# A change to a kernel

A Trainium2 kernel in raw Bass. Each change is traced through the code before it is run; then its result is given, and at the end why.

## The inputs

From the reference program:

~~~python
D_MODEL = 1024
BATCH = 1
SEQ = 1024
DEPTH = 2
DEC_BATCH = 8
DEC_SEQ = 1
PAST_LEN = 8192
PAGE_SIZE = 128
D_LRU = D_MODEL // 2
LRU_HEADS = 8
LRU_HD = D_LRU // LRU_HEADS
LRU_C = 8.0
CONV_W = 4
RET_HEADS = 4
RET_DK = D_MODEL // 16
RET_DV = 2 * RET_DK
D_RET = RET_HEADS * RET_DV
ROPE_BASE = 10000.0
SSD_HD = 64
D_SSD = D_MODEL // 2
SSD_HEADS = D_SSD // SSD_HD
SSD_GROUPS = 2
SSD_DSTATE = 128
SSD_CONV_DIM = D_SSD + 2 * SSD_GROUPS * SSD_DSTATE
D_MIX = D_LRU + D_RET + D_SSD
IN_SIZES = (D_LRU, D_LRU, RET_HEADS * RET_DK, RET_HEADS * RET_DK, D_RET, D_RET, D_SSD, SSD_CONV_DIM, SSD_HEADS)
D_IN = 2 * D_LRU + 2 * RET_HEADS * RET_DK + 2 * D_RET + D_SSD + SSD_CONV_DIM + SSD_HEADS
CHUNK = 128
D_FF = 128 * ((8 * D_MODEL // 3 + 127) // 128)
FFN_CONV_W = 3
EPS = 1e-6
kernel_name = 'hybrid_lru_retention_ssd_convffn_step'
~~~

The reference program's inputs, by name, type and shape:

~~~text
x_prompt: float32 [1, 1024, 1024]
x_sample: float32 [8, 1, 1024]
state_lru_conv: float32 [2, 8, 3, 512]
state_lru_h: float32 [2, 8, 512]
state_ret: float32 [2, 8, 4, 64, 128]
state_ssd_conv: float32 [2, 8, 3, 1024]
state_ssd: float32 [2, 8, 8, 64, 128]
state_ffn_conv: float32 [2, 8, 2, 2816]
norm_mix_g: float32 [2, 1024]
w_in: float32 [2, 1024, 4104]
lru_conv_w: float32 [2, 4, 512]
lru_conv_b: float32 [2, 512]
lru_wr: float32 [2, 8, 64, 64]
lru_br: float32 [2, 512]
lru_wi: float32 [2, 8, 64, 64]
lru_bi: float32 [2, 512]
lru_lambda: float32 [2, 512]
ret_norm_g: float32 [2, 4, 128]
ssd_conv_w: float32 [2, 4, 1024]
ssd_conv_b: float32 [2, 1024]
ssd_dt_bias: float32 [2, 8]
ssd_a_log: float32 [2, 8]
ssd_d: float32 [2, 8]
ssd_norm_g: float32 [2, 512]
w_out: float32 [2, 1536, 1024]
norm_ffn_g: float32 [2, 1024]
ffn_w_up: float32 [2, 1024, 5632]
ffn_conv_w: float32 [2, 3, 2816]
ffn_conv_b: float32 [2, 2816]
ffn_w_down: float32 [2, 2816, 1024]
norm_final_g: float32 [1024]
~~~

## The kernel

This version passes the check below. Parts that the changes do not touch are left out, as marked.

~~~python
from contextlib import ExitStack
import numpy as np
import concourse.bass as bass
from concourse import mybir
ALU = mybir.AluOpType
ACT = mybir.ActivationFunctionType
F32 = mybir.dt.float32
F32R = mybir.dt.float32r
AX_X = mybir.AxisListType.X
P = 128
D_MODEL, SEQ, DEPTH, DEC = 1024, 1024, 2, 8
PAST_LEN = 8192
T = SEQ + DEC
NG = 3
TG = T // NG
KD = D_MODEL // P
CHUNK = 128
NCH = SEQ // CHUNK
# ... lines 19 to 25 left out
EPS = 1e-6
# ... lines 27 to 32 left out
FIRST_ENTRIES, PER_BLOCK, LAST_ENTRIES = 8, 18, 22
# ... lines 34 to 91 left out
    for ms, points in zip(DURING, POINTS):
# ... lines 93 to 95 left out
        at, upto, done = {}, 0.0, 0.0
# ... lines 97 to 110 left out
        for point, _ in points:
# ... lines 112 to 119 left out
LOOPED = FB - 2
ENTRIES = FIRST_ENTRIES + PER_BLOCK * LOOPED + LAST_ENTRIES
PIECES = FIRST_ENTRIES + 22 * LOOPED + 26
DOWNS = KD * LOOPED + 12
# ... lines 124 to 129 left out
        self.nc, self.ctx, self.before = nc, ctx, before
        self.sems, self.count, self.at, self.delta = {}, {}, {}, {}
        self.loops, self.turns = [], {}
    def sem(self, kind):
        if kind not in self.sems:
            self.sems[kind] = self.ctx.enter_context(self.nc.semaphore(kind))
        return self.sems[kind]
    def on(self, kind, key=None, n=1):
        self.count[kind] = self.count.get(kind, 0) + n
        self.at[kind, key] = (self.count[kind], [x for x, _ in self.loops])
        return self.sem(kind), n
    def loop(self, name, turns, var):
        return _Loop(self, name, turns, var)
    def value(self, kind, key, last=False):
        src = self.before or self
        if (kind, key) not in src.at:
# ... lines 146 to 154 left out
    def after(self, kind, key=None):
        return self.sem(kind), self.value(kind, key)
class Line:
    def __init__(self, sg, kind):
        self.sg, self.kind, self.n = sg, kind, 0
    def step(self):
        self.n += 1
        return self.sg.on(self.kind, self.n)
    def last(self):
        return self.sg.after(self.kind, self.n)
def pick(tile, base, blk, stride, off, n=1):
    if isinstance(blk, int):
        at = base + blk * stride + off
# ... lines 168 to 185 left out
def build(nc, io, ctx, before):
    sg = Signals(nc, ctx, before)
    def sb(name, shape, dt=F32):
        return ctx.enter_context(nc.sbuf_tensor("sb_" + name, shape, dt))
    x = sb("x", [P, KD, T])
    w_raw = sb("w_raw", [P, 2, 1024])
    w_hi = sb("w_hi", [P, 2, 1024], F32R)
    w_lo = sb("w_lo", [P, 2, 1024], F32R)
# ... lines 194 to 197 left out
    rstd = sb("rstd", [P, T])
    raw = sb("raw", [P, 2, T + 3])
    par = sb("par", [P, NPAR])
    gains = sb("gains", [P, (2 * DEPTH + 1) * KD])
    ident = sb("ident", [P, P])[:]
    ones = sb("ones", [P, P])
    gf = sb("gf", [P, KD])
    small = sb("small", [P, 64])
    rt = sb("rt", [P, NCH + 1])
# ... lines 207 to 212 stand in the diff
        pt = mx("pt", [P, 6, T])
        h_hi = mx("h_hi", [P, KD, T], F32R)
        ch = mx("ch", [P, 3584])
        ev = mx("ev", [P, 2, T])
# ... lines 217 to 226 left out
    fpt = sb("fpt", [P, 2, T])
    rawx = sb("rawx", [P, 1024])
    wsum = sb("wsum", [P, 512])
    tab = sb("tab", [P, T])
    ps = ctx.enter_context(nc.psum_tensor("ps", [P, 8, 512], F32))
# ... lines 232 to 261 left out
    def g3(ap):
        return ap.rearrange("p (g n) -> p g n", g=NG)
# ... lines 264 to 268 left out
    M0 = 2
    LAST_IN = RING["in", INS[-1], NG - 1]
    def xt(u):
        return pt[:, 2:4, :] if u in (2, 4) else xt2[:]
    def values_ready(u):
        r = RING["in", TILE0[UNITS[u]] + 3, NG - 1]
        return sg.after(f"p_free{r % NB}", r)
    def Y(u):
        if u == 4:
            return h_hi[:, KD - 2:KD, :], h_lo[:, KD - 2:KD, :]
# ... lines 279 to 284 stand in the diff
        return ap.rearrange("p (g n) -> p g n", g=2)
    def pair_bank(b):
# ... lines 287 to 291 left out
    def w_place(t, e):
        r = e % 3
        return t[:, r // 2, 512 * (r % 2):512 * (r % 2) + 512]
# ... lines 295 to 300 left out
        sem, n = sg.sem(f"f_raw{f % 3}"), 16 * (f // 3 + 1)
# ... lines 302 to 308 left out
    def seen(kind, layer, b, n, ahead=0):
        per, first, step = STEPS[kind]
# ... lines 311 to 318 left out
    def d_freed(layer, b, n):
        if isinstance(b, int):
            return sg.sem("d_free"), layer * DOWNS + (b * KD + n + M0)
        return sg.sem("d_free"), layer * DOWNS + b * KD + (n + M0)
# ... lines 323 to 330 left out
    def h_cols(t, k, g):
        at = (I1 if k < 4 else I2) * 4 * H + (k % 4) * H
        if g == 0:
            return flat(t)[:, at:at + TG]
        if g == 2:
            return flat(t)[:, at + 4 * H + 2 * TG - H:at + 5 * H]
        step = 4 * H - TG
        return flat(t)[:, at + TG:at + TG + 2 * step].rearrange("p (a n) -> p a n", a=2)[:, :, 0:TG // 2]
    def h_row(t, k):
        i = I1 if k < 4 else I2
        return t[:, i:i + 2, k % 4, :]
    y2_hi = p_hi[:, I7].rearrange("p k n -> p (k n)").rearrange("p (j n) -> p j n", j=2)
# ... lines 343 to 351 stand in the diff
    block = ctx.enter_context(nc.Block())
    @block.sync
    def _(sp):
        def step():
            sp.sem_inc(sg.sem("sync_steps"), 1)
        sp.dma_start(w_raw[:, 0, :], io["w"][0]).then_inc(sg.sem("w_raw0"), 16)
        sp.dma_start(gains[:], io["gains"]).then_inc(*sg.on("gains_loaded", None, 16))
# ... lines 359 to 362 left out
        sp.dma_start(ident, io["con"][:, 0:P]).then_inc(*sg.on("ident_loaded", None, 16))
# ... lines 364 to 367 left out
        with sp.Fori(0, DEPTH) as layer, sg.loop("layer", DEPTH, layer):
# ... lines 369 to 374 left out
            def more(upto):
                while fill[0] < min(upto, MIXS):
                    weights(fill[0])
# ... lines 378 to 386 stand in the diff
                step()
                sp.dma_start(io["proj"][i], ev[:, EV[i], :]).then_inc(*sg.on(f"ev_stored{EV[i]}", i, 16))
# ... lines 389 to 614 left out
            sp.dma_start(w_raw[:, 1, :], io["w"][layer * SLOTS + (SLOTS + 1)]).then_inc(sg.sem("w_raw1"), 16)
            for j in range(2):
                sp.wait_ge(sg.sem(f"ffn_stored{j}"), layer * (16 * FB) + 16 * FB)
# ... lines 618 to 628 stand in the diff
        for kind in ("old_rows", "small_stored", "rows_stored", "ffn_stored0", "ffn_stored1", "y_stored0", "y_stored1"):
            sp.wait_ge(sg.sem(kind), (before or sg).count.get(kind, 16))
            step()
    @block.gpsimd
    def _(pool):
        pool.wait_ge(*sg.after("ones_ready"))
        pool.nop().then_inc(sg.sem("w_split_done"), FREE)
        def hi_of(o, a, cols):
            nc.gpsimd.tensor_tensor(o, a, ones[:, 0:1].to_broadcast([P, cols]), ALU.mult).then_inc(sg.sem("w_hi_done"), 1)
# ... lines 638 to 640 left out
        with pool.Fori(0, DEPTH) as layer, sg.loop("layer", DEPTH, layer):
            with pool.Fori(0, PAIRS - 1) as i, sg.loop("split", PAIRS - 1, i):
                for q in range(2):
# ... lines 644 to 647 left out
                    lo_of(w_lo[:, q, :], w_raw[:, q, :], w_hi[:, q, :]).then_inc(sg.sem("w_split_done"), 1)
            def lo(b, e, src):
                r = e if b is None else e + 2
                pool.wait_ge(*seen("f_hi", layer, b, e + 1))
                lo_of(w_place(w_lo, r), src, w_place(w_hi, r)).then_inc(sg.sem("f_lo"), 1)
            def los_done(b, e):
                pool.wait_ge(*seen("f_lo", layer, b, e))
            def sums_done(b, n):
# ... lines 656 to 693 left out
            def split_half(q, h, n):
# ... lines 695 to 697 left out
                return lo_of(w_lo[:, q, s], w_raw[:, q, s], w_hi[:, q, s])
# ... lines 699 to 701 left out
            pool.wait_ge(*seen("f_done", layer, LOOPED, turn(19)))
            split_half(0, 0, 2)
            pool.wait_ge(*seen("f_done", layer, LOOPED, turn(20)))
# ... lines 705 to 710 stand in the diff
        behind = []
        def weights_done():
            if behind:
                q, r = behind.pop()
                pe.wait_ge(*sg.after("p_ready", r))
                pe.nop().then_inc(sg.sem(f"w_used{q}"), 1)
        def three(o, wh, wl, ah, al, first, last):
            mm(o, wh, ah, start=first, stop=False)
            mm(o, wh, al, start=False, stop=False)
            return mm(o, wl, ah, start=False, stop=last)
# ... lines 721 to 724 left out
        def bank(r):
# ... lines 726 to 730 left out
        def in_piece(p):
            _, i, g = p
# ... lines 733 to 744 left out
        def out_piece(p):
            _, u, mo, g = p
# ... lines 747 to 753 left out
            yh, yl = Y(u)
# ... lines 755 to 761 left out
        def first_out_pieces(u, pieces):
# ... lines 763 to 766 left out
            yh, yl = Y(u)
# ... lines 768 to 782 left out
        def fin_piece(p):
            _, mo, g = p
# ... lines 785 to 789 left out
            for k in range(4):
                yh, yl = Y(4 + k // 2)
# ... lines 792 to 805 left out
        def token_sums(key, freed=None):
            for c in range(NCH + 1):
                s = slice(c * CHUNK, min((c + 1) * CHUNK, T))
                ins = mm(ps[0:s.stop - s.start, 7, c:c + 1], rstd[:, s], ones[:, 0:1], start=True, stop=True)
                if c == 0 and freed:
                    ins.then_inc(sg.sem(freed), 1)
            ins.then_inc(*sg.on("tok_sum", key))
# ... lines 813 to 873 left out
        def decode_s(u):
            for w in range(2):
                for h in range(4):
                    v = tok[0:8, w, 56 + 4 * u + h:57 + 4 * u + h].to_broadcast([8, 64])
                    c0, r0 = 256 + 16 * w + 8 * (h // 2), 64 * (h % 2)
# ... lines 879 to 929 left out
        def gates(u, j):
            pe.wait_ge(*sg.after("conv_done", (u, j)))
            for g in range(NG):
# ... lines 933 to 937 left out
                else:
                    pe.wait_ge(*sg.after("sig", (u - 1, 2 * NG + n - 2)))
# ... lines 940 to 947 left out
        for _ in range(20):
            mm(ps[:, 3, 0:128], ones[:], ones[:], start=True, stop=True)
        with pe.Fori(0, DEPTH) as layer, sg.loop("layer", DEPTH, layer):
            def tile_k(bank0, q, k, last):
                w = slice(k * P, (k + 1) * P)
                return three_wide(ps[:, bank0:bank0 + 3, :], w_hi[:, q, w], w_lo[:, q, w], h_hi[:, k, :], h_lo[:, k, :],
                                  k == 0, last)
            slot_ready(0)
            pe.wait_ge(sg.sem("d_free"), layer * DOWNS + (M0 - 1))
            for k in range(5):
                pe.wait_ge(sg.sem("h_split"), layer * KD + (k + 1))
                tile_k(4, 0, k, False)
            slot_ready(1)
# ... lines 961 to 979 stand in the diff
                for g, (c0, n) in enumerate(DT):
# ... lines 981 to 990 stand in the diff
            for c in range(NCH + 1):
                g, n = c // 3, min(CHUNK, T - c * CHUNK)
                q = slice(32 * g, 32 * g + 8)
                o = ps[0:n, 4 + g, 8 * (c % 3):8 * (c % 3) + 8]
                ins = mm(o, dtT[q, c % 3 * CHUNK:c % 3 * CHUNK + n], ident[q, 32 * g:32 * g + 8], start=True, stop=True)
# ... lines 996 to 998 left out
            for u in range(2):
                at = PLAN[u]
                if u == 1:
                    pe.wait_ge(*sg.after("da_ready"))
                    pe.wait_ge(*sg.after("sig", (0, 2 * NG - 1)))
                    mm(ps[:, 7, 128:192], C("causal", 0, 128), tok[:, 1, 0:64], start=True, stop=True)
                    mm(ps[:, 7, 192:256], ones[:], tok[:, 1, 0:64], start=True, stop=True).then_inc(*sg.on("cum_done"))
                run(at["pre"])
                if u == 1:
                    pe.wait_ge(*sg.after("cum_copied"))
                    mm(ps[0:64, 6, 0:128], tok[:, 2, 0:64], ident, start=True, stop=True).then_inc(*sg.on("cumT_done"))
# ... lines 1010 to 1034 left out
            def entry_ready(b, e):
                pe.wait_ge(*seen("f_lo", layer, b, e + 1))
            def product(b, bank0, e, panel):
                r = e + 2
                wh, wl = w_place(w_hi, r), w_place(w_lo, r)
# ... lines 1040 to 1046 left out
                ins.then_inc(sg.sem("f_done"), 1)
            def plain_tile(j):
# ... lines 1049 to 1051 left out
                for k in range(KD):
# ... lines 1053 to 1063 left out
                    if k % 4 == 3:
                        ins.then_inc(sg.sem("f_done"), 1)
                    if j == 1 and k == 3:
                        spread_rstd("ffn")
            def up_pair(b, pair):
# ... lines 1069 to 1073 left out
                else:
                    pe.wait_ge(*d_freed(layer, b, -1))
# ... lines 1076 to 1079 left out
                else:
                    pe.wait_ge(*seen("f_ev", layer, b, 0))
                    pe.wait_ge(*d_freed(layer, b, 0))
# ... lines 1083 to 1094 left out
            def down_piece(b, p, e, at, ys):
                if p < 2:
                    pe.wait_ge(*seen("f_ev", layer, b, 13 + p))
                else:
                    pe.wait_ge(*d_freed(layer, b, p - 1))
                wh, wl = w_place(w_hi, e + 2), w_place(w_lo, e + 2)
                n = 2 * len(ys)
                for k in range(n):
                    w = slice((at + k) * P, (at + k + 1) * P)
# ... lines 1104 to 1109 stand in the diff
                pe.wait_ge(*sg.after(f"p_free{b_}", last))
            token_sums("ffn")
            for j in range(1, 4):
                plain_tile(j)
            with pe.Fori(0, LOOPED) as b, sg.loop("ffn", LOOPED, b):
# ... lines 1115 to 1117 left out
                for p in range(KD):
                    if p % 2 == 0:
                        entry_ready(b, 14 + p // 2)
                    down_piece(b, p, 14 + p // 2, 2 * (p % 2), [Yf(False)])
# ... lines 1122 to 1124 left out
            for p in range(KD):
                if p == 4:
                    pe.wait_ge(*seen("f_split", layer, LOOPED, 2))
# ... lines 1128 to 1153 stand in the diff
        line = Line(sg, "act_line")
        def gain(m, g):
            return gains[:, g * KD + m:g * KD + m + 1] if isinstance(g, int) else gains[:, bass.ds(g * KD + m, 1)]
        def square(m, key):
            if m >= 2:
                act.wait_ge(*sg.after("sq_used", (key, m - 2)))
# ... lines 1160 to 1169 stand in the diff
            af(rt[:], rt[:], ACT.Sqrt).then_inc(*sg.on("tok_root", key))
        def root_table(u):
            af(small[:, 8 + u:9 + u], ones[:, 0:1], ACT.Sqrt)
        def y_free(u):
            if u == 4:
                act.wait_ge(*sg.after("p_ready", LAST_IN))
            elif u == 5:
                act.wait_ge(*sg.after("p_ready", RING["out", 3, KD - 1, NG - 1]))
            elif u > 0:
                act.wait_ge(*sg.after("p_ready", RING["out", u - 1, KD - 1, NG - 1]))
# ... lines 1180 to 1190 left out
        def tap_s(u, j):
# ... lines 1192 to 1196 left out
            af(tile, raw[:, j % 2, 3:T + 3], ACT.Identity, bias=A("ssd_b", t),
               scale=A("ssd_w", 4 * t + 3)).then_inc(*sg.on("tap", (u, j)))
        def tap_l(u, j):
            t = 2 * u + j
            act.wait_ge(*sg.after(f"raw_loaded{j}", (u, j)))
            af(pt[:, XC[u] + j, :], raw[:, j, 3:T + 3], ACT.Identity, bias=A("lru_b", t),
               scale=A("lru_w", 4 * t + 3)).then_inc(*sg.on("tap", (u, j)))
# ... lines 1204 to 1242 left out
        def widen_values(u):
            act.wait_ge(*sg.after("rope_done", u))
            act.wait_ge(*values_ready(u))
            for h in range(2):
                wide = raw[:, 1, 0:1024].rearrange("p (b h n) -> p b h n", b=DEC, h=2)[:, :, h, :]
# ... lines 1248 to 1257 left out
        def tail(u):
            act.wait_ge(*sg.after("sy_ready", u))
            if u < 4:
                act.wait_ge(*line.last())
                af(junk[0:8, :], ps[0:8, 6, 0:256], ACT.Square, accum_out=ss[0:8, 8:9]).then_inc(*sg.on("ss_done", u))
# ... lines 1263 to 1270 left out
            af(rr[:, 0:n], rr[:, 0:n], ACT.Sqrt).then_inc(*sg.on("rr_root", u))
# ... lines 1272 to 1275 left out
            yh, _ = Y(u)
# ... lines 1277 to 1282 left out
            for j in range(2):
                act.wait_ge(*sg.after("turned", (u, j)))
                af(yh[:, j, 0:SEQ].rearrange("p (a n) -> p a n", a=2), ps[:, 4 + 2 * j:6 + 2 * j, :], ACT.Identity,
                   scale=g[:, j:j + 1]).then_inc(*sg.on("y_hi", (u, j)))
# ... lines 1287 to 1295 left out
        af(rgc[:, 0, 0:1], ones[:, 0:1], ACT.Square)
        act.wait_ge(sg.sem("w_raw0"), 16)
        af(w_hi[:, 0, :], w_raw[:, 0, :], ACT.Identity).then_inc(*sg.on("first_hi", 0))
        act.wait_ge(*sg.after("gains_loaded"))
        for m in range(KD):
            if m == 5:
# ... lines 1302 to 1311 stand in the diff
            af(rgc[:, :, 1], rgc[:, :, 0], ACT.Exp, scale=-1.0).then_inc(*sg.on("lam_exp"))
# ... lines 1313 to 1323 stand in the diff
                q = slice(32 * g, 32 * g + 8)
                ins = af(dtT[q, 0:n], ps[q, 3, 0:n], ACT.Identity)
            ins.then_inc(*sg.on("dt_taken"))
            act.wait_ge(*sg.after("tok_spread", "mix"))
            af(rstd[:, 512:1024], ps[:, 3, :], ACT.Identity).then_inc(*sg.on("rstd_half"))
# ... lines 1329 to 1333 left out
            af(tok[:, 3, :], tok[:, 3, :], ACT.Exp, scale=-1.0).then_inc(*sg.on("dt_exp"))
            for u in range(2):
                if u == 1:
# ... lines 1337 to 1343 left out
                    af(tok[0:64, 3:5, 0:64], ps[0:64, 6, 0:128].rearrange("p (a n) -> p a n", a=2),
                       ACT.Identity).then_inc(*sg.on("cumT_ready"))
                    act.wait_ge(*sg.after("small_stored", (0, 1)))
                    act.wait_ge(*sg.after("y_split", 0))
                for j in range(2):
                    t = 2 * u + j
                    for g in range(NG):
# ... lines 1351 to 1354 left out
                        af(pt[:, 4 + j, gc(g)], ps[:, b0 + 1, 0:TG], ACT.Sigmoid,
                           bias=A("bi", t)).then_inc(*sg.on("sig", (u, n)))
# ... lines 1357 to 1359 left out
                act.wait_ge(*sg.after("sig", (u, 2 * NG - 1)))
                for j in range(2):
                    t = 2 * u + j
                    af((T0, T1)[j], pt[:, RG[u] + j, :], ACT.Tanh, scale=rgc[:, t, 3:4]).then_inc(*sg.on("tanh", (u, j)))
                    act.wait_ge(*sg.after("tanh", (u, j)))
                    af(pt[:, RG[u] + j, :], pt[:, RG[u] + j, :], ACT.Exp,
                       scale=rgc[:, t, 4:5]).then_inc(*sg.on("r_exp", (u, j)))
                    act.wait_ge(*sg.after("r_exp", (u, j)))
                    act.wait_ge(*sg.after("gated", (u, j)))
                    af(pt[:, XC[u] + j, :], pt[:, RG[u] + j, :], ACT.Square).then_inc(*sg.on("r_square", (u, j)))
# ... lines 1370 to 1428 left out
            def hi_row(m):
                af(h_row(p_hi, m), x[:, m, :].rearrange("p (a n) -> p a n", a=2), ACT.Identity,
                   scale=gf[:, m:m + 1]).then_inc(*sg.on("pn_hi", ("h", m)))
# ... lines 1432 to 1503 left out
            def tap(b, blk, tag, j):
                act.wait_ge(*seen("f_gate", layer, b, j + 1))
                wt = A_dyn(blk, j)
                af(fpt[:, j, :], raw[:, j, 2:T + 2], ACT.Identity, bias=wt[3],
                   scale=wt[2]).then_inc(*sg.on("ffn_tap", (tag, j)))
# ... lines 1509 to 1532 left out
            def next_block(b):
                for e in range(3):
                    hi(b, e, 1)
                act.wait_ge(*seen("f_done", layer, b, 0, 1))
# ... lines 1537 to 1554 left out
            act.wait_ge(*seen("f_done", layer, None, 1))
# ... lines 1556 to 1576 left out
            def next_tile(m):
                act.wait_ge(*d_freed(layer, LOOPED, 5 + m))
                refresh(m, layer * 2 + 2, "next")
            next_tile(0)
            hi(LOOPED, 19)
            next_tile(1)
            next_tile(2)
# ... lines 1584 to 1592 stand in the diff
        line = Line(sg, "dve_line")
        stt = v.scalar_tensor_tensor
        def add_square(m, key):
            dve.wait_ge(*sg.after("sq_tile", (key, m)))
            if m == 0:
                v.tensor_copy(rstd[:], ev[:, 0, :]).then_inc(*sg.on("sq_used", (key, 0)))
# ... lines 1599 to 1604 stand in the diff
        def part(m, g, key):
            dve.wait_ge(*sg.after("h_hi", (key, m)))
            gp = gains[:, bass.ds(g * KD + m, 1)] if not isinstance(g, int) else gains[:, g * KD + m:g * KD + m + 1]
            stt(h_lo[:, m, :], x[:, m, :], gp, h_hi[:, m, :].bitcast(F32),
                ALU.mult, ALU.subtract).then_inc(sg.sem("h_split"), 1)
        def token_norm(key, sums):
            dve.wait_ge(*sg.after("tok_sum", key))
            v.tensor_scalar(rt[:, 0:NCH], sums[:, 0:NCH], 1.0 / D_MODEL, EPS, ALU.mult, ALU.add)
            v.tensor_scalar(rt[0:DEC, NCH:NCH + 1], sums[0:DEC, NCH:NCH + 1], 1.0 / D_MODEL, EPS, ALU.mult,
                            ALU.add).then_inc(*sg.on("tok_ms", key))
            dve.wait_ge(*sg.after("tok_root", key))
            v.reciprocal(rt[:], rt[:]).then_inc(*sg.on("tok_rstd", key))
        def take_rstd():
            dve.wait_ge(*sg.after("tok_spread", "mix"))
            v.tensor_copy(rstd[:, 0:512], ps[:, 7, :])
            dve.wait_ge(*sg.after("rstd_half"))
            v.tensor_copy(rstd[:, SEQ:T], ps[:, 4, 400:408]).then_inc(*sg.on("rstd_ready", "mix"))
            dve.wait_ge(*sg.after("rstd_ready", "mix"))
        def evict(p):
# ... lines 1624 to 1626 left out
            if p[0] == "in":
                _, i, g = p
# ... lines 1629 to 1637 left out
                v.tensor_tensor(into, o, rstd[:, gc(g)], ALU.mult).then_inc(*sg.on(f"p_free{r % NB}", r))
            else:
                mo, g = p[-2:]
                v.tensor_tensor(x[:, mo, gc(g)], o, x[:, mo, gc(g)], ALU.add).then_inc(*sg.on(f"p_free{r % NB}", r))
# ... lines 1642 to 1671 left out
        def rope_cos(u, j):
# ... lines 1673 to 1679 left out
            stt(raw[:, j, 0:T], raw[:, j, 0:T], sc, T1, ALU.mult, ALU.mult)
        def rope_sin(u, j):
            sc = 1.0 if j == 0 else RET_DK ** -0.5
            stt(pt[:, j, :], pt[:, j, :], sc, T0, ALU.mult, ALU.mult).then_inc(*line.step())
        def rope_sum(u, j):
            dve.wait_ge(*line.last())
            ins = v.tensor_tensor(pt[:, j, :], pt[:, j, :], raw[:, j, 0:T], ALU.add)
# ... lines 1687 to 1694 stand in the diff
            rope_sum(u, j)
        def masked_queries(u):
            v.memset(qm, 0.0).then_inc(*line.step())
            dve.wait_ge(*line.last())
            for h in range(2):
                q = slice(64 * h, 64 * h + 64)
# ... lines 1701 to 1833 left out
        def tail(u):
# ... lines 1835 to 1844 left out
            v.tensor_scalar(rr[:, 0:n], ss[:, 0:n], 1.0 / w, EPS, ALU.mult, ALU.add).then_inc(*sg.on("rr_ms", u))
            dve.wait_ge(*sg.after("rr_root", u))
            v.reciprocal(rr[:, 0:n], rr[:, 0:n]).then_inc(*line.step())
# ... lines 1848 to 1852 left out
            for j in range(2):
# ... lines 1854 to 1858 left out
                v.tensor_tensor(o, o, ro.unsqueeze(2).to_broadcast([P, NCH, 128]), ALU.mult).then_inc(*sg.on("scaled", (u, j)))
# ... lines 1860 to 1864 left out
            yh, yl = Y(u)
# ... lines 1866 to 1884 left out
            if u == 4:
                pre = PLAN[5]["pre"]
                run(pre[:2])
                rope_sin(5, 1)
                run(pre[2:4])
# ... lines 1890 to 1895 stand in the diff
        v.nop().then_inc(sg.sem("d_free"), M0)
        v.nop().then_inc(sg.sem("par_free"), FREE)
        def first_lo(q):
# ... lines 1899 to 1902 left out
            v.tensor_tensor(w_lo[:, q, :], w_raw[:, q, :], w_hi[:, q, :].bitcast(F32),
                            ALU.subtract).then_inc(sg.sem("w_split_done"), 1)
        first_lo(0)
        dve.wait_ge(*sg.after("gains_loaded"))
        for m in range(KD):
# ... lines 1908 to 1921 stand in the diff
                                 gains[:, bass.ds(layer * (2 * KD), KD)].unsqueeze(2).to_broadcast([P, KD, SSD_H]),
                                 ALU.mult).then_inc(*sg.on("wdt_ready"))
            for kind, tiles in (("ssd", 8), ("lru", 4)):
                pv = A(kind + "_prev", 0, 24 * tiles).rearrange("p (t k b) -> p t k b", t=tiles, k=3)
                w = A(kind + "_w", 0, 4 * tiles).rearrange("p (t f) -> p t f", f=4)[:, :, 0:3]
                v.tensor_tensor(pv, pv, w.unsqueeze(3).to_broadcast([P, tiles, 3, DEC]), ALU.mult).then_inc(*line.step())
# ... lines 1928 to 1930 left out
            def log1p(e, s, s2, p):
                v.tensor_scalar(s, e, 2.0, None, ALU.add).then_inc(*line.step())
                dve.wait_ge(*line.last())
                v.reciprocal(s, s).then_inc(*line.step())
# ... lines 1935 to 1941 left out
                for n in (15, 13, 11, 9, 7, 5, 3):
                    stt(p, p, 1.0 / n, s2, ALU.add, ALU.mult).then_inc(*line.step())
                    dve.wait_ge(*line.last())
                stt(p, p, 1.0, s, ALU.add, ALU.mult).then_inc(*line.step())
# ... lines 1946 to 1954 left out
            v.tensor_scalar(rgc[:, :, 3], rgc[:, :, 2], 8.0, None, ALU.mult).then_inc(*line.step())
            dve.wait_ge(*line.last())
# ... lines 1957 to 1966 stand in the diff
            dve.wait_ge(*line.last())
            bias = A("dt_bias", 0, 8)
            for g in range(NG):
                n = 3 if g < 2 else 2
                o = tok[:, 2, 24 * g:24 * g + 8 * n].rearrange("p (c h) -> p c h", h=8)
                ins = v.tensor_tensor(o, ps[:, 4 + g, 0:8 * n].rearrange("p (c h) -> p c h", h=8),
                                      rt[:, 3 * g:3 * g + n].unsqueeze(2).to_broadcast([P, n, 8]), ALU.mult)
# ... lines 1974 to 1977 left out
            v.tensor_tensor(o, o, bias.unsqueeze(1).to_broadcast([P, 8, 8]), ALU.add).then_inc(*sg.on("dt_in"))
# ... lines 1979 to 1985 left out
            stt(tok[:, 1, :].rearrange("p (c h) -> p c h", h=8), tok[:, 0, :].rearrange("p (c h) -> p c h", h=8),
                     -1.0, small[:, 0:8].unsqueeze(1).to_broadcast([P, 9, 8]), ALU.mult, ALU.mult).then_inc(*sg.on("da_ready"))
# ... lines 1988 to 1990 left out
            for u in range(2):
# ... lines 1992 to 2010 left out
                for j in range(2):
                    dve.wait_ge(*sg.after("sig", (u, NG * j + NG - 1)))
# ... lines 2013 to 2098 left out
            def gp(m):
# ... lines 2100 to 2157 left out
            def piece_done(b, n, ahead=0):
                dve.wait_ge(*seen("f_done", layer, b, n, ahead))
# ... lines 2160 to 2244 left out
            def down(b, p, mo):
                piece_done(b, 15 + p)
                v.tensor_tensor(g3(x[:, mo, :]), down_bank(p)[:, :, 0:TG], g3(x[:, mo, :]),
                                ALU.add).then_inc(sg.sem("d_free"), 1)
# ... lines 2249 to 2251 left out
            v.tensor_copy(rstd[:, SEQ:T], ps[:, 4, 400:408]).then_inc(*sg.on("rstd_ready", "ffn"))
# ... lines 2253 to 2294 left out
            y_rest(LOOPED, 0, y2_hi, y2_lo, 0).then_inc(sg.sem("f_split"), 1)
            y_rest(LOOPED, 0, y2_hi, y2_lo, 1).then_inc(sg.sem("f_split"), 1)
            for p in range(2, 4):
# ... lines 2298 to 2332 stand in the diff
    log_g = np.log1p(-np.exp2(-5.0 - np.arange(RET_H, dtype=f8)))
    i = np.arange(CHUNK, dtype=f8)
# ... lines 2335 to 2448 left out
    d["gains"] = np.concatenate(g + [tiles(i["norm_final_g"])], axis=1)
# ... lines 2450 to 2478 left out
        at = np.argsort(order)
# ... lines 2480 to 2498 left out
    io = {k: nc.dram_tensor(k, a.shape, F32, kind="ExternalInput").ap() for k, a in arrays.items()}
    for k, shape in OUTS.items():
        io[k] = nc.dram_tensor(k, shape, F32, kind="ExternalOutput").ap()
# ... lines 2502 to 2509 left out
    before = program(bacc.Bacc("TRN2", target_bir_lowering=False, num_devices=1, dynamic_dma_scratch_size=1024), arrays, None)
# ... lines 2511 to 2514 left out
~~~

## The check

Each version is built for the chip and then run in the instruction-level simulator with its race detector on. The run must end, and the outputs must be finite and agree with the reference within bounds. A version can fail by a data race, a semaphore race, a deadlock, NaN or inf, wrong values, a read of memory that it has not written, or a refusal by the build. The simulator fills memory that was never written with NaN and refuses most reads of bytes that still belong to an earlier tile.

## Change 1, to the kernel above

~~~diff
--- before.py
+++ after.py
@@ -207,6 +207,7 @@
     ss = sb("ss", [P, 2 * NCH + 2])
     rr = sb("rr", [P, 2 * NCH + 2])
     rgc = sb("rgc", [P, 4, 6])
+    eps = sb("eps", [P, 2])
     with ExitStack() as mixer:
         def mx(name, shape, dt=F32):
             return mixer.enter_context(nc.sbuf_tensor("sb_" + name, shape, dt))
@@ -279,6 +280,12 @@
         return y_hi[:], y_lo[:]
     DT = [(0, 384), (384, 384), (768, T - 768)]
     dtT = ch[:, 3072:3456]
+    LAST_CHUNKS = [(0, 128, 256), (384, 512, 640), (768, 896, T - CHUNK)]
+    POOL_TILES = [(5, 6), (5, 6), (5,)]
+    def tg(g):
+        return slice(DT[g][0], DT[g][0] + DT[g][1])
+    def sums_ready(layer):
+        return sg.sem("sums_part"), layer * NG + NG
     n0, n1 = slice(0, H), slice(H, T)
     ta, tb = tab[:, n0], tab[:, n1]
     def g2(ap):
@@ -343,9 +350,9 @@
     y2_lo = p_lo[:, I7].rearrange("p k n -> p (k n)").rearrange("p (j n) -> p j n", j=2)
     P1_BANK, P5_BANK, P2_BANK, P6_BANK = (6, 4), (4, 6), 2, 0
     def out_tile(m):
-        return ev[:, m, :] if m < 2 else pt[:, m - 2, :]
-    def parts(m):
-        return [slice(0, 512), slice(512, T)] if m in (0, KD - 1) else [slice(0, T)]
+        return fpt[:, m - 5, :] if m in (5, 6) else raw[:, 0, 0:T] if m == 7 else pt[:, m, :]
+    def y_tiles(g):
+        return [m for m in range(KD) if m not in POOL_TILES[g]]
     fourths = [panel4[:, k, :] for k in range(4)]
     def Yf(last):
         return (y2_hi, y2_lo) if last else (y_hi[:], y_lo[:])
@@ -378,9 +385,9 @@
                     fill[0] += 1
             def spill(i):
                 if i == 24:
-                    sp.wait_ge(*sg.after("t0_scaled"))
+                    sp.wait_ge(*sg.after("tile_scaled", 0))
                 elif i == 25:
-                    sp.wait_ge(*sg.after("t1_scaled"))
+                    sp.wait_ge(*sg.after("tile_scaled", 1))
                 else:
                     last = RING["in", i, NG - 1]
                     sp.wait_ge(*sg.after(f"p_free{last % NB}", last))
@@ -618,11 +625,11 @@
                 step()
         for name in ("lru", "ssd", "ffn"):
             sp.dma_start(io[f"o_{name}_old"], io[f"i_{name}_old"]).then_inc(*sg.on("old_rows", None, 16))
-        for m in range(KD):
-            for n, s in enumerate(parts(m)):
-                sp.wait_ge(*sg.after("y_ready", (m, n)))
+        for g in range(NG):
+            for m in y_tiles(g):
+                sp.wait_ge(*sg.after("y_ready", (m, g)))
                 step()
-                sp.dma_start(io["y"][m][:, s], out_tile(m)[:, s]).then_inc(*sg.on(f"y_stored{m % 2}", (m, n), 16))
+                sp.dma_start(io["y"][m][:, tg(g)], out_tile(m)[:, tg(g)]).then_inc(*sg.on("y_stored0", (m, g), 16))
         for q in range(2):
             sp.wait_ge(sg.sem(f"w_raw{q}"), 16 * (DEPTH * PAIRS + 1))
             step()
@@ -705,6 +712,12 @@
             split_half(0, 1, 3).then_inc(sg.sem("w_split_done"), 1)
             pool.wait_ge(*seen("f_done", layer, LOOPED, turn(21)))
             split_half(1, 0, 4).then_inc(sg.sem("w_split_done"), 1)
+        for g in range(NG):
+            pool.wait_ge(*sg.after("rstd_half", ("last", g)))
+            for m in POOL_TILES[g]:
+                pool.wait_ge(*sg.after("rstd_half", ("y", m)))
+                nc.gpsimd.tensor_tensor(out_tile(m)[:, tg(g)], out_tile(m)[:, tg(g)], tab[:, tg(g)],
+                                        ALU.mult).then_inc(*sg.on("y_pool", (m, g)))
     @block.tensor
     def _(pe):
         mm = nc.tensor.matmul
@@ -961,19 +974,21 @@
             pe.wait_ge(sg.sem("d_free"), layer * DOWNS + M0)
             for k in range(5):
                 tile_k(0, 1, k, False)
+            pe.wait_ge(sg.sem("h_split"), layer * KD + 6)
+            tile_k(0, 1, 5, False)
             for k in range(5, KD):
                 pe.wait_ge(sg.sem("h_split"), layer * KD + (k + 1))
                 ins = tile_k(4, 0, k, k == KD - 1)
-            ins.then_inc(*sg.on("t0_ready"))
-            for k in range(5, KD):
+            ins.then_inc(*sg.on("tile_ready", 0))
+            for k in range(6, KD):
                 ins = tile_k(0, 1, k, k == KD - 1)
-                if k == 5:
+                if k == 6:
                     ins.then_inc(sg.sem("w_used0"), 1)
-            ins.then_inc(*sg.on("t1_ready"))
+            ins.then_inc(*sg.on("tile_ready", 1))
             pe.wait_ge(*sg.after("ident_loaded"))
             pe.wait_ge(*sg.after("const_loaded"))
             pe.wait_ge(*sg.after("ones_ready"))
-            pe.wait_ge(*sg.after("sums_done"))
+            pe.wait_ge(*sums_ready(layer))
             token_sums("mix", "w_used1")
             pe.wait_ge(*sg.after("wdt_ready"))
             for k in range(KD):
@@ -981,10 +996,10 @@
                     ins = mm(ps[32 * g:32 * g + 8, 3, 0:n], A("wdt", 8 * k, 8), x[:, k, c0:c0 + n],
                              start=k == 0, stop=k == KD - 1)
             ins.then_inc(*sg.on("dt_done"))
-            pe.wait_ge(*sg.after("t1_free"))
+            pe.wait_ge(*sg.after("tile_free", 1))
             run([("in", 26, 0)])
             pe.wait_ge(*sg.after("dt_taken"))
-            pe.wait_ge(*sg.after("t0_free"))
+            pe.wait_ge(*sg.after("tile_free", 0))
             spread_rstd("mix")
             run([("in", 26, 1)])
             pe.wait_ge(*sg.after("rstd_ready", "mix"))
@@ -1104,6 +1119,18 @@
                     yh, yl = ys[k // 2]
                     ins = three_wide(down_bank(p), wh[:, w], wl[:, w], yh[:, k % 2, :], yl[:, k % 2, :], k == 0, k == n - 1)
                 ins.then_inc(sg.sem("f_done"), 1)
+            def last_piece():
+                wh, wl = w_place(w_hi, 23), w_place(w_lo, 23)
+                for g in range(NG):
+                    for k in range(4):
+                        w = slice(k * P, (k + 1) * P)
+                        yh, yl = Yf(k >= 2)
+                        ins = three(ps[:, g, 0:DT[g][1]], wh[:, w], wl[:, w], yh[:, k % 2, tg(g)], yl[:, k % 2, tg(g)],
+                                    k == 0, k == 3)
+                    if g < NG - 1:
+                        ins.then_inc(*sg.on("last_part", g))
+                    else:
+                        ins.then_inc(sg.sem("f_done"), 1)
             plain_tile(0)
             for b_ in range(NB):
                 last = max(r for r in RING.values() if r % NB == b_)
@@ -1128,26 +1155,30 @@
                 if p % 2 == 0:
                     entry_ready(LOOPED, 14 + p // 2)
                 down_piece(LOOPED, p, 14 + p // 2, 2 * (p % 2), [Yf(p >= 4)])
-            for p in range(KD, 12):
+            for p in range(KD, 11):
                 entry_ready(LOOPED, 10 + p)
                 down_piece(LOOPED, p, 10 + p, 0, [Yf(False), Yf(True)])
-        pe.wait_ge(*sg.after("sq_used", ("next", KD - 2)))
-        token_sums("most")
-        pe.wait_ge(*sg.after("sq_tile", ("next", KD - 1)))
-        for c in range(NCH + 1):
-            s = slice(c * CHUNK, min((c + 1) * CHUNK, T))
-            ins = mm(ps[0:s.stop - s.start, 3, c:c + 1], ev[:, 1, s], ones[:, 0:1], start=True, stop=True)
-        ins.then_inc(*sg.on("tok_sum", "last"))
-        pe.wait_ge(sg.sem("d_free"), DEPTH * DOWNS + M0)
-        for _ in range(4):
-            mm(ps[:, 4, 0:128], ones[:], ones[:], start=True, stop=True)
-        pe.wait_ge(*sg.after("tok_rstd", "last"))
-        for c in range(NCH + 1):
-            n = min(CHUNK, T - c * CHUNK)
-            o = ps[:, c // 4, (c % 4) * CHUNK:(c % 4) * CHUNK + n]
-            ins = nc.tensor.transpose(o, rt[0:n, c:c + 1].to_broadcast([n, P]), ident[0:n, 0:n])
-            if c in (3, NCH):
-                ins.then_inc(*sg.on("spread", c // 4 - c // NCH))
+            entry_ready(LOOPED, 21)
+            pe.wait_ge(*d_freed(layer, LOOPED, 10))
+            last_piece()
+        def last_sums(g):
+            pe.wait_ge(*sg.after("sums_part", ("next", g)))
+            for n, c0 in enumerate(LAST_CHUNKS[g]):
+                ins = mm(ps[:, 5 + g, n:n + 1], rstd[:, c0:c0 + CHUNK], ones[:, 0:1], start=True, stop=True)
+            ins.then_inc(*sg.on("tok_sum", ("last", g)))
+        def last_spread(g):
+            pe.wait_ge(*sg.after("tok_rstd", ("last", g)))
+            for n, c0 in enumerate(LAST_CHUNKS[g]):
+                at = c0 - DT[g][0]
+                ins = nc.tensor.transpose(ps[:, g, at:at + CHUNK], rt[:, NG * g + n:NG * g + n + 1].to_broadcast([P, P]),
+                                          ident)
+            ins.then_inc(*sg.on("spread", g))
+        last_sums(0)
+        last_sums(1)
+        last_spread(0)
+        last_sums(2)
+        last_spread(1)
+        last_spread(2)
     @block.scalar
     def _(act):
         af = nc.scalar.activation
@@ -1160,10 +1191,12 @@
             af(ev[:, m % 2, :], x[:, m, :], ACT.Square).then_inc(*sg.on("sq_tile", (key, m)))
         def part(m, g, key):
             af(h_hi[:, m, :], x[:, m, :], ACT.Identity, scale=gain(m, g)).then_inc(*sg.on("h_hi", (key, m)))
+        def last_square(g, key):
+            if g == 0:
+                act.wait_ge(*sg.after("sq_used", (key, KD - 3)))
+            af(ev[:, 1, tg(g)], x[:, KD - 1, tg(g)], ACT.Square).then_inc(*sg.on("sq_tile", (key, "last", g)))
         def refresh(m, g, key):
             square(m, key)
-            if m == KD - 2:
-                act.wait_ge(sg.sem("f_done"), layer * PIECES + PIECES)
             part(m, g, key)
         def root(key):
             act.wait_ge(*sg.after("tok_ms", key))
@@ -1302,10 +1335,15 @@
                 act.wait_ge(sg.sem("w_raw1"), 16)
                 af(w_hi[:, 1, :], w_raw[:, 1, :], ACT.Identity).then_inc(*sg.on("first_hi", 1))
             act.wait_ge(*sg.after(f"x_loaded{m}"))
-            part(m, 0, "start")
-        for m in range(KD):
+            if m < KD - 2:
+                part(m, 0, "start")
+        for m in range(KD - 1):
             square(m, "start")
+        for g in range(NG):
+            last_square(g, "start")
         with act.Fori(0, DEPTH) as layer, sg.loop("layer", DEPTH, layer):
+            for m in (KD - 2, KD - 1):
+                part(m, layer * 2, "top")
             act.wait_ge(*sg.after("par_loaded"))
             af(rgc[:, :, 0], A("lam", 0, 4), ACT.Abs).then_inc(*line.step())
             act.wait_ge(*line.last())
@@ -1313,11 +1351,11 @@
             af(small[:, 0:8], A("a_log", 0, 8), ACT.Exp).then_inc(*sg.on("a_exp"))
             af(gf[:], gains[:, bass.ds((layer * 2 + 1) * KD, KD)], ACT.Identity).then_inc(*sg.on("gf_ready"))
             act.wait_ge(sg.sem("h_split"), layer * KD + KD)
-            act.wait_ge(*sg.after("sums_done"))
-            act.wait_ge(*sg.after("t0_ready"))
-            af(g3(ev[:, 0, :]), ps[:, 4:7, 0:TG], ACT.Identity).then_inc(*sg.on("t0_free"))
-            act.wait_ge(*sg.after("t1_ready"))
-            af(g3(ev[:, 1, :]), ps[:, 0:3, 0:TG], ACT.Identity).then_inc(*sg.on("t1_free"))
+            act.wait_ge(*sums_ready(layer))
+            act.wait_ge(*sg.after("tile_ready", 0))
+            af(g3(ev[:, 0, :]), ps[:, 4:7, 0:TG], ACT.Identity).then_inc(*sg.on("tile_free", 0))
+            act.wait_ge(*sg.after("tile_ready", 1))
+            af(g3(ev[:, 1, :]), ps[:, 0:3, 0:TG], ACT.Identity).then_inc(*sg.on("tile_free", 1))
             root("mix")
             act.wait_ge(*sg.after("dt_done"))
             for g, (_, n) in enumerate(DT):
@@ -1584,9 +1622,35 @@
             hi(LOOPED, 20)
             next_tile(3)
             hi(LOOPED, 21)
-            for m in range(4, KD):
+            for m in (4, 5):
                 next_tile(m)
-        root("last")
+            act.wait_ge(*d_freed(layer, LOOPED, 5 + KD - 2))
+            square(KD - 2, "next")
+            af(eps[:, 1:2], ones[:, 0:1], ACT.Sqrt)
+            for g in range(NG):
+                act.wait_ge(*(sg.after("sq_used", ("x", g)) if g < NG - 1 else d_freed(layer, LOOPED, 5 + KD - 1)))
+                last_square(g, "next")
+        def copy_rstd(g):
+            act.wait_ge(*sg.after("spread", g))
+            af(tab[:, tg(g)], ps[:, g, 0:DT[g][1]], ACT.Identity).then_inc(*sg.on("rstd_half", ("last", g)))
+        def last_root(g):
+            act.wait_ge(*sg.after("tok_sum", ("last", g)))
+            af(rt[:, NG * g:NG * g + NG], ps[:, 5 + g, 0:NG], ACT.Sqrt, scale=1.0 / D_MODEL,
+               bias=eps[:, 0:1]).then_inc(*sg.on("tok_root", ("last", g)))
+        def store_pool(g):
+            for m in POOL_TILES[g]:
+                act.wait_ge(*sg.after("y_pool", (m, g)))
+                act.dma_start(io["y"][m][:, tg(g)], out_tile(m)[:, tg(g)]).then_inc(*sg.on("y_stored1", (m, g), 16))
+        for m in (5, 6):
+            af(out_tile(m), x[:, m, :], ACT.Identity, scale=gain(m, 2 * DEPTH)).then_inc(*sg.on("rstd_half", ("y", m)))
+        last_root(0)
+        last_root(1)
+        copy_rstd(0)
+        last_root(2)
+        copy_rstd(1)
+        copy_rstd(2)
+        for g in range(NG):
+            store_pool(g)
     @block.vector
     def _(dve):
         v = nc.vector
@@ -1599,6 +1663,11 @@
             else:
                 dve.wait_ge(*sg.after("sq_used", (key, m - 1)))
                 v.tensor_tensor(rstd[:], rstd[:], ev[:, m % 2, :], ALU.add).then_inc(*sg.on("sq_used", (key, m)))
+        def last_add(g, key):
+            dve.wait_ge(*sg.after("sq_tile", (key, "last", g)))
+            if g == 0:
+                dve.wait_ge(*sg.after("sq_used", (key, KD - 2)))
+            v.tensor_tensor(rstd[:, tg(g)], rstd[:, tg(g)], ev[:, 1, tg(g)], ALU.add).then_inc(*sg.on("sums_part", (key, g)))
         def refresh(m, g, key):
             add_square(m, key)
             part(m, g, key)
@@ -1687,8 +1756,6 @@
             if (u, j) in ((4, 1), (5, 0)):
                 ins.then_inc(*sg.on("rope_done", u))
                 dve.wait_ge(*sg.after("rope_done", u))
-            else:
-                ins.then_inc(*sg.on("rope_half", u))
         def rope(u, j):
             rope_cos(u, j)
             rope_sin(u, j)
@@ -1890,6 +1957,7 @@
                 rope_sum(5, 1)
         v.memset(rt[:], 1.0)
         v.memset(ss[:], 1.0)
+        v.memset(eps[:], EPS)
         v.memset(rr[:], 1.0).then_inc(*line.step())
         v.memset(ones[:], 1.0).then_inc(*sg.on("ones_ready"))
         dve.wait_ge(*line.last())
@@ -1908,14 +1976,15 @@
             if m == 5:
                 first_lo(1)
             dve.wait_ge(*sg.after(f"x_loaded{m}"))
-            part(m, 0, "start")
+            if m < KD - 2:
+                part(m, 0, "start")
         for m in range(KD - 1):
             add_square(m, "start")
+        for g in range(NG):
+            last_add(g, "start")
         with dve.Fori(0, DEPTH) as layer, sg.loop("layer", DEPTH, layer):
-            dve.wait_ge(sg.sem("sq_tile"), layer * KD + KD)
-            dve.wait_ge(sg.sem("sq_used"), layer * KD + (KD - 1))
-            v.tensor_tensor(rstd[:], rstd[:], ev[:, 1, :], ALU.add).then_inc(*sg.on("sums_done"))
-            v.nop().then_inc(*sg.on("sq_used", "mix"))
+            for m in (KD - 2, KD - 1):
+                part(m, layer * 2, "top")
             dve.wait_ge(*sg.after("par_loaded"))
             v.tensor_tensor(A("wdt", 0, 64).rearrange("p (k h) -> p k h", h=SSD_H),
                                  A("wdt", 0, 64).rearrange("p (k h) -> p k h", h=SSD_H),
@@ -1957,10 +2026,10 @@
             v.tensor_scalar(rgc[:, :, 4], rgc[:, :, 2], -8.0, None, ALU.mult).then_inc(*sg.on("lam_ready"))
             token_norm("mix", ps[:, 7, 0:NCH + 1])
             take_rstd()
-            dve.wait_ge(*sg.after("t0_free"))
-            v.tensor_tensor(ev[:, 0, :], ev[:, 0, :], rstd[:], ALU.mult).then_inc(*sg.on("t0_scaled"))
-            dve.wait_ge(*sg.after("t1_free"))
-            v.tensor_tensor(ev[:, 1, :], ev[:, 1, :], rstd[:], ALU.mult).then_inc(*sg.on("t1_scaled"))
+            dve.wait_ge(*sg.after("tile_free", 0))
+            v.tensor_tensor(ev[:, 0, :], ev[:, 0, :], rstd[:], ALU.mult).then_inc(*sg.on("tile_scaled", 0))
+            dve.wait_ge(*sg.after("tile_free", 1))
+            v.tensor_tensor(ev[:, 1, :], ev[:, 1, :], rstd[:], ALU.mult).then_inc(*sg.on("tile_scaled", 1))
             run(in_tile(26))
             dve.wait_ge(*sg.after("dt_turned"))
             v.memset(tok[:, 2, :], 0.0).then_inc(*line.step())
@@ -2298,35 +2367,42 @@
                 down(LOOPED, p, p)
             dve.wait_ge(*seen("f_split", layer, LOOPED, 2))
             v.nop().then_inc(*sg.on("par_free"))
-            for mo in range(KD):
+            for mo in range(KD - 1):
                 if mo < 4:
                     dve.wait_ge(*d_freed(layer, LOOPED, mo + 1))
-                if mo == KD - 1:
-                    add_square(mo - 1, "next")
                 down(LOOPED, 4 + mo, mo)
-                if mo == KD - 1:
-                    part(mo - 1, layer * 2 + 2, "next")
-                elif mo >= 1:
+                if mo >= 1:
                     refresh(mo - 1, layer * 2 + 2, "next")
-            part(KD - 1, layer * 2 + 2, "next")
-        dve.wait_ge(*sg.after("tok_sum", "most"))
-        v.tensor_scalar(rt[:, 0:NCH], ps[:, 7, 0:NCH], 1.0 / D_MODEL, EPS, ALU.mult, ALU.add)
-        v.tensor_scalar(rt[0:DEC, NCH:NCH + 1], ps[0:DEC, 7, NCH:NCH + 1], 1.0 / D_MODEL, EPS, ALU.mult,
-                        ALU.add).then_inc(*line.step())
-        dve.wait_ge(*line.last())
-        dve.wait_ge(*sg.after("tok_sum", "last"))
-        stt(rt[:, 0:NCH], ps[:, 3, 0:NCH], 1.0 / D_MODEL, rt[:, 0:NCH], ALU.mult, ALU.add)
-        stt(rt[0:DEC, NCH:NCH + 1], ps[0:DEC, 3, NCH:NCH + 1], 1.0 / D_MODEL, rt[0:DEC, NCH:NCH + 1], ALU.mult,
-            ALU.add).then_inc(*sg.on("tok_ms", "last"))
-        dve.wait_ge(*sg.after("tok_root", "last"))
-        v.reciprocal(rt[:], rt[:]).then_inc(*sg.on("tok_rstd", "last"))
-        wide = ps[:, 0:3, :].rearrange("p a n -> p (a n)")
-        for m in range(KD):
-            gp = gains[:, 2 * DEPTH * KD + m:2 * DEPTH * KD + m + 1]
-            for n, s in enumerate(parts(m)):
-                if m == 0:
-                    dve.wait_ge(*sg.after("spread", n))
-                stt(out_tile(m)[:, s], x[:, m, s], gp, wide[:, s], ALU.mult, ALU.mult).then_inc(*sg.on("y_ready", (m, n)))
+            add_square(KD - 2, "next")
+            for g in range(NG):
+                if g < NG - 1:
+                    dve.wait_ge(*sg.after("last_part", g))
+                else:
+                    piece_done(LOOPED, 15 + 11)
+                xg = x[:, KD - 1, tg(g)]
+                ins = v.tensor_tensor(xg, ps[:, g, 0:DT[g][1]], xg, ALU.add)
+                if g < NG - 1:
+                    ins.then_inc(*sg.on("sq_used", ("x", g)))
+                else:
+                    ins.then_inc(sg.sem("d_free"), 1)
+                last_add(g, "next")
+        def last_rstd(g):
+            dve.wait_ge(*sg.after("tok_root", ("last", g)))
+            v.reciprocal(rt[:, NG * g:NG * g + NG], rt[:, NG * g:NG * g + NG]).then_inc(*sg.on("tok_rstd", ("last", g)))
+        def scale_out(g, ms):
+            for m in ms:
+                gp = gains[:, 2 * DEPTH * KD + m:2 * DEPTH * KD + m + 1]
+                stt(out_tile(m)[:, tg(g)], x[:, m, tg(g)], gp, ps[:, g, 0:DT[g][1]], ALU.mult,
+                    ALU.mult).then_inc(*sg.on("y_ready", (m, g)))
+        last_rstd(0)
+        last_rstd(1)
+        dve.wait_ge(*sg.after("spread", 0))
+        scale_out(0, y_tiles(0)[:2])
+        last_rstd(2)
+        scale_out(0, y_tiles(0)[2:])
+        for g in (1, 2):
+            dve.wait_ge(*sg.after("spread", g))
+            scale_out(g, y_tiles(g))
     return sg
 def constants():
     f8 = np.float64
~~~

### Trace

1. Hunks in diff order.
- `eps` [P,2] is added, 8 bytes per partition.
- Helpers are added: `LAST_CHUNKS`, `POOL_TILES`, `tg`, `sums_ready`.
- `out_tile` moves to `pt[:, 0..4]`, `fpt` for tiles 5 and 6, and `raw[:, 0, 0:T]` for 7.
- `spill` uses `tile_scaled`. The y stores go by column group, on `y_stored0`.
- Pool gains a tail multiplying `fpt` by `tab`.
- PE: tile 1's k=5 moves earlier; `tile_ready`, `tile_free` and `sums_ready` replace old names; `last_piece` uses banks 0-2; the final sums use banks 5-7; the spreads use banks 0-2.
- ACT: `last_square`, parts 6 and 7 at the layer top, `last_root`, `copy_rstd`, stores on `y_stored1`.
- DVE: `last_add`, the `rope_half` increment gone, `eps` memset, split last add, `scale_out`.

2. Column groups. T = 1032 and `DT` = (0,384), (384,384), (768,264). `LAST_CHUNKS[2]` = (768, 896, 904). The last chunk covers 904..1031 and lands at `at` = 136, columns 136..263 of bank 2, rewriting 136..255 with the same tokens' values. Each group fits 512 fp32. Full 128-row chunks mean all of `rt[:, 0:9]` is defined.

3. Counts of `h_split`. Before the loop there are 6 increments; each layer adds 2 at the top and 6 from refresh(0..5). At layer 0 the top brings it to 8 and `next` to 14; at layer 1 the top brings 16. PE waits `layer * KD + 6` for k=5: 6 and 14, both met by the sixth tile. Tiles 6 and 7 need 7 and 8, or 15 and 16. These agree.

4. `sums_part`: three at the start, three per layer. `sums_ready` asks for 3 at layer 0 and 6 at layer 1, met by start and by layer 0's `next`. `sq_used`: 7 at the start, then 7 plus ("x",0), ("x",1) per layer, all from DVE in one order. `last_square(0)` waits for tile 5's use of `ev[:, 1]`, the previous occupant of that slot. `sq_tile` is 10 at the start and 10 per layer. Other waits on `rope_half` or ("sq_used","mix") could stand only in left-out lines; none is printed.

5. Does the moved h part lose the removed wait on `PIECES`? ACT's `last_square(2, "next")` waits `d_freed(layer, LOOPED, 12)`. DVE raises that after `piece_done(LOOPED, 15 + 11)`, and PE's last matmul raises that `f_done`; the tensor engine completes matmuls in program order, by the Trainium skill's page "TensorE: Matmul & The Clock Gate". So part 6 at the next layer's top follows every piece, and DVE's part follows through `h_hi`.

6. `last_piece`: entry 21 gives r = 23, the same weights as `10 + p` with p = 11. The wait is for 10 downs, so p = 9 is drained. Layer 1's top confirms the bank alternation: banks 4-6 need 11 downs, banks 0-2 need 12. DVE adds bank 0 while PE fills bank 1. `d_free` gains 7 in the loop and one at g = 2, keeping 12 in the tail.

7. `last_sums(0)` writes bank 5, last read by down p = 10. `sums_part` ("next",0) follows `add_square(6)`, whose square waited for 11 downs. Closed. Bank 7 took `token_sums` at the same place before. `last_spread(g)` overwrites bank g after `tok_rstd`, which descends from DVE's completed add of that bank.

8. Circular wait? PE runs sums 0, sums 1, spread 0, sums 2, spread 1, spread 2. ACT runs root 0, root 1, copy 0, root 2, copy 1, copy 2. DVE runs rstd 0, rstd 1, two scale-outs, rstd 2. Root 2 needs sums 2, after spread 0, which needs rstd 0 only. Pool needs ACT's copies and the tile 5/6 products; ACT waits on Pool only in `store_pool`, last. No cycle. `eps` was set before `ones_ready`. Pool's operands `fpt` and `tab` are both SBUF fp32, which is legal.

9. Who reads bank 0 after spread 0? ACT: `act.wait_ge(*sg.after("spread", g))` then `af(tab[:, tg(g)], ps[:, g, 0:DT[g][1]], ACT.Identity)`. DVE: `dve.wait_ge(*sg.after("spread", 0))` then `scale_out(0, ...)`, reading `ps[:, g, 0:DT[g][1]]`. Both start on the same increment, on all four quadrants. Neither waits for the other: `rstd_half` ("last",0) is awaited by Pool only, and no ACT instruction here waits for `y_ready`. Group 1 repeats it in bank 1, group 2 in bank 2. "PSUM — Partial Sum Buffer" states that two engines on one bank and quadrant collide, a ScalarE read against a VectorE read included, and that the readers mostly get wrong data. This stays open as an unordered bank conflict. Whether the simulator's detector counts two reads is not stated.

10. Are the new output buffers free? `pt[:, 0..4]` was used by the old output code after all pieces; it still is. `fpt` is written by ACT after `d_freed` 12; the printed user is the FFN tap. `raw[:, 0, 0:T]` is new for tile 7 and written by DVE in `scale_out`. In the FFN `raw` holds the conv input (`af(fpt[:, j, :], raw[:, j, 2:T + 2], ...)`). Sync waits `ffn_stored{j}` at each layer's end. If the last block's store reads `raw[:, 0]`, in the printed lines only sync waits for it; sync's later work waits for DVE, and no printed line carries that completion back to DVE. The store's source is in left-out lines, so this is a second possible race, not a proven one.

11. Final stores: `y_stored0` is one stream from sync, `y_stored1` five DMAs from ACT; sync waits both totals. Every (m, g) is covered: groups 0 and 1 give six tiles plus two, group 2 seven plus one.

12. Weighing. Counts, waits, banks for writes and values all agree; no deadlock or unwritten read appears. The remaining faults are of one kind: ACT's `copy_rstd` and DVE's `scale_out` reading the same bank on one signal, met first and on every schedule open to overlap, and DVE's write of `raw[:, 0]` against a store whose source is hidden. The forecast is a data race or bank conflict, with real doubt, since two reads may not be counted.

Verdict before the run: it fails with a data race (chance of passing: 45 in 100).

### Result

The version failed with a data race.

~~~text
PsumBankConflict: PSUM bank conflict (core 0): Activation READ(ps) and the earlier DVE READ(ps) both use PSUM bank 0, partitions 0-31, and nothing orders them: the earlier instruction is DVE instruction #2489 and engine Activation is only synchronized with DVE instructions through #2486.
Prior Instruction I-13646 : DVE TensorScalarPtr out=[dt.float32@sb_pt_set+1032:[[6192, 128], [1, 384]]] in=[dt.float32@sb_x_set+1032:[[8256, 128], [1, 384]], dt.float32@sb_gains_set+33:[[40, 128], [1, 1]], dt.float32@ps_set:[[4096, 128], [1, 384]]] op0=AluOpType.mult reverse0=False op1=AluOpType.mult reverse1=False apply_transpose=False is_tensor_scalar_addr=False is_scalar_tensor_tensor=True is_tensor_tensor_scan=False negate_second_output=False  update:S[y_ready]++1
Current Instruction I-10226 : ACT Activation wait:S[spread]>=1 out=[dt.float32@sb_tab_set:[[1032, 128], [1, 384]]] in=[dt.float32@ps_set:[[4096, 128], [1, 384]], 0, 1, 0] func=ActivationFunctionType.Identity  update:S[rstd_half]++1
~~~

## Trying a fix

Step 9 found this fault. `scale_out(0, ...)` is DVE instruction #2489, reading `ps` bank 0, and `copy_rstd(0)` is the Activation read waiting `S[spread]>=1`, ordered behind DVE only through #2486. Making DVE wait for each copy's `rstd_half` orders all three groups.

~~~diff
--- before.py
+++ after.py
@@ -2397,10 +2397,10 @@
         last_rstd(0)
         last_rstd(1)
-        dve.wait_ge(*sg.after("spread", 0))
+        dve.wait_ge(*sg.after("rstd_half", ("last", 0)))
         scale_out(0, y_tiles(0)[:2])
         last_rstd(2)
         scale_out(0, y_tiles(0)[2:])
         for g in (1, 2):
-            dve.wait_ge(*sg.after("spread", g))
+            dve.wait_ge(*sg.after("rstd_half", ("last", g)))
             scale_out(g, y_tiles(g))
     return sg
~~~

ACT copies bank g after `spread`, and DVE reads it only after that copy, so both reads and PE's write are ordered. `copy_rstd(0)` needs `last_root(1)` and spread 0, neither of which needs DVE's `scale_out`; root 2 and copy 1 likewise, and copy 2 needs, through `last_rstd(2)`, only the first two scale-outs of group 0, which wait for copy 0, so no cycle appears. All `rstd_half` increments printed come from ACT. The main risk is hidden until now: DVE's later write of `raw[:, 0, 0:T]` against an FFN store whose source is left out. Chance of passing: 77 in 100.

The patched version passed the check.

The run confirms that the patched version passes, though it was not run on a chip. The patch cures the fault: each bank's two reads are now ordered. It gives up their overlap. The opposite order would not work with the instructions as they stand. If `copy_rstd(0)` waited for the last `y_ready` of group 0, it would wait for scale-outs that follow `last_rstd(2)`, which needs `last_root(2)`, and ACT issues that root only after `copy_rstd(0)`. That is a deadlock unless the order on one of the engines is changed too. The wait for groups 1 and 2 was not tested alone, so its need rests on the code.

## Why change 1 failed

The deciding rule is that two engines may not use one PSUM bank and quadrant at once, reads included. It stands in the Trainium skill's page "PSUM — Partial Sum Buffer". In the kernel before the change, only DVE is printed reading the final spread.

On a chip the outputs could be wrong if the two reads overlap in time (not run): the page reports overlapping streams of ScalarE reads and VectorE reads raising the collision error on 20 of 20 executes, with colliding readers mostly getting wrong data.

The trace in hindsight. Step 9 decided the case. The doubt it left, whether the detector counts two reads, is settled by the message: it does. The second possible fault, in steps 10 and 12 (DVE writing `raw[:, 0]` against a store), rested on left-out lines. The patched version keeps that write and passes the check, so the check finds no race there.

To carry over. When a change gives a second engine an access, even a read, to a PSUM bank that another engine uses, check that something orders the two accesses or that they use different banks or different quadrants. A signal from the common producer orders neither reader against the other.
